# A change to a kernel

A Trainium2 kernel in Tile. Each change is traced through the code before it is run; then its result is given, and at the end why.

## The inputs

From the reference program:

~~~python
D_MODEL = 1024
BATCH = 1
SEQ = 1024
DEPTH = 2
GRID_W = 64
CTX_LEN = 256
HEAD = 64
D_RWKV = D_MODEL // 2
H_RWKV = D_RWKV // HEAD
D_CONV = D_MODEL // 4
D_FOUR = D_MODEL - D_RWKV - D_CONV
FOUR_GROUP = 64
G_FOUR = D_FOUR // FOUR_GROUP
LORA_W = 64
LORA_A = 64
LORA_G = 128
D_RWKV_IN = 3 * D_RWKV + 2 * LORA_W + 2 * LORA_A + LORA_G
RWKV_SPLITS = (D_RWKV, 2 * D_RWKV, 3 * D_RWKV, 3 * D_RWKV + LORA_W, 3 * D_RWKV + 2 * LORA_W,
               3 * D_RWKV + 2 * LORA_W + LORA_A, 3 * D_RWKV + 2 * LORA_W + 2 * LORA_A)
D_IN = D_RWKV_IN + 3 * D_CONV + D_FOUR
CONV_W = 3
N_GROUPS = 4
EXPERTS_PER_GROUP = 8
N_EXPERTS = N_GROUPS * EXPERTS_PER_GROUP
TOP_K = 2
D_EXPERT = D_MODEL // 2
MOE_BLOCK = 128
RMS_EPS = 1e-6
GN_EPS = 64e-5
kernel_name = "hybrid_rwkv7_shortconv_fourier_hmoe_dit"
_drawn_inputs = setup_inputs
def setup_inputs(seed: int = 0) -> dict:
    key = jax.random.key(seed)
    k = jax.random.split(key, 32)
    f32 = jnp.float32
    L, D = DEPTH, D_MODEL
    def nrm(i, shape, s):
        return jax.random.normal(k[i], shape, f32) * s
    return {
        "x": nrm(0, (BATCH, SEQ, D), 1.0),
        "c": nrm(1, (BATCH, D), 1.0),
        "ctx": nrm(2, (BATCH, CTX_LEN, D), 1.0),
        "c_ctx": nrm(3, (D,), 1.0),
        "ada_w": nrm(4, (L, D, 6 * D), 0.5 * D ** -0.5),
        "ada_b": nrm(5, (L, 6 * D), 0.02),
        "norm1_g": 1.0 + nrm(6, (L, D), 0.05),
        "norm2_g": 1.0 + nrm(7, (L, D), 0.05),
        "w_in": nrm(8, (L, D, D_IN), D ** -0.5),
        "mu_shift": jax.random.uniform(k[9], (L, D_RWKV_IN), f32),
        "decay_w0": jax.random.uniform(k[10], (L, 2, D_RWKV), f32, -6.0, -1.0),
        "decay_w2": nrm(11, (L, 2, LORA_W, D_RWKV), 0.5 * LORA_W ** -0.5),
        "iclr_a0": nrm(12, (L, 2, D_RWKV), 0.1),
        "iclr_a2": nrm(13, (L, 2, LORA_A, D_RWKV), 0.5 * LORA_A ** -0.5),
        "gate_g2": nrm(14, (L, LORA_G, D_RWKV), LORA_G ** -0.5),
        "k_k": 0.85 + nrm(15, (L, D_RWKV), 0.05),
        "k_a": 1.0 + nrm(16, (L, D_RWKV), 0.05),
        "r_k": nrm(17, (L, H_RWKV, HEAD), 0.1),
        "gn_w": 1.0 + nrm(18, (L, D_RWKV), 0.05),
        "gn_b": nrm(19, (L, D_RWKV), 0.02),
        "conv_w": nrm(20, (L, CONV_W, D_CONV), 0.5),
        "conv_gain": 1.0 + nrm(21, (L, D_CONV), 0.05),
        "four_gain": 1.0 + nrm(22, (L, D_FOUR), 0.05),
        "w_out": nrm(23, (L, D, D), D ** -0.5),
        "router_g_w": nrm(24, (L, D, N_GROUPS), D ** -0.5),
        "router_g_b": nrm(25, (L, N_GROUPS), 0.01),
        "router_e_w": nrm(26, (L, D, N_EXPERTS), D ** -0.5),
        "router_e_b": nrm(27, (L, N_EXPERTS), 0.01),
        "exp_gate": nrm(28, (L, N_EXPERTS, D, D_EXPERT), D ** -0.5),
        "exp_up": nrm(29, (L, N_EXPERTS, D, D_EXPERT), D ** -0.5),
        "exp_down": nrm(30, (L, N_EXPERTS, D_EXPERT, D), D_EXPERT ** -0.5),
        "final_g": 1.0 + nrm(31, (D,), 0.05),
    }
def setup_inputs(seed=0):
    import zlib
    import numpy as np
    out = dict(_drawn_inputs(seed))
    spreads = {}
    factors = {'decay_w2': 4.782,
     'iclr_a0': 5.141,
     'k_a': 2.698,
     'gn_w': 4.719,
     'gn_b': 7.865,
     'conv_gain': 3.537,
     'four_gain': 3.595,
     'router_g_b': 20.278,
     'router_e_b': 21.201,
     'norm2_g': 2.686}
    for name, (base, spread) in spreads.items():
        noise = np.random.default_rng([zlib.crc32(name.encode()), seed]).standard_normal(out[name].shape)
        drawn = base * np.exp(spread * noise) if base else spread * noise
        out[name] = __import__('jax').numpy.asarray(drawn.astype(out[name].dtype))
    for name, factor in factors.items():
        out[name] = (out[name] * factor).astype(out[name].dtype)
    return out
~~~

## The kernel

This version passes the check below. Parts that the changes do not touch are left out, as marked.

~~~python
import math
import numpy as np
import concourse.bass as bass
import concourse.tile as tile
import concourse.bacc as bacc
from concourse import mybir
F32 = mybir.dt.float32
F32R = mybir.dt.float32r
I32 = mybir.dt.int32
U32 = mybir.dt.uint32
AF = mybir.ActivationFunctionType
OP = mybir.AluOpType
AX = mybir.AxisListType
PSUM = bass.MemoryType.PSUM
DRAM = bass.MemoryType.DRAM
P = 128
D = 1024
L = 1024
LC = 256
T = L + LC
NT = T // P
KD = D // P
DEPTH = 2
# ... lines 24 to 27 left out
C = 64
# ... lines 29 to 34 left out
NL, NH, NW, N2 = 14, 16, 9, 4
PS1 = 3
HT, HC = T // 2, NCH // 2
Q = 32 * C + 32
U_ = 2 * Q
VOFF = {}
_o = 0
for _n, _w in (("g1", 8), ("mu", 15), ("w0", 8), ("a0", 8), ("kk", 4), ("ka", 4), ("rk", 4), ("gnw", 4),
               ("gnb", 4), ("cw", 6), ("cg", 2), ("fg", 2), ("g2", 8), ("ab", 48)):
    VOFF[_n] = (_o, _w)
    _o += _w
NV = _o
class K:
    def __init__(self, tc, a):
        self.tc, self.nc, self.a = tc, tc.nc, a
    def vec(self, n, i=0, w=None):
        o, ww = VOFF[n]
        return self.vt[:, o + i:o + i + (w or 1)]
    def ld(self, shape, dt):
        return self.sp.tile(shape, dt, name="ld", bufs=NL)
    def hl(self, shape, dt):
        return self.sp.tile(shape, dt, name="hl", bufs=NH)
    def wk(self, shape, dt):
        return self.sb.tile(shape, dt, name="wk", bufs=NW)
    def split(self, hi, lo, src, eng=None):
        nc = self.nc
        nc.scalar.activation(hi, src, AF.Copy)
        (eng or nc.vector).tensor_tensor(lo, src, hi.bitcast(F32), op=OP.subtract)
    def consts(self, pool):
        nc, a = self.nc, self.a
        self.ident = pool.tile([P, P], F32, name="ident")
        nc.sync.dma_start(self.ident, a["ident"])
# ... lines 67 to 80 left out
        self.mc = pool.tile([P, 16, 2], F32, name="mc")
        self.tri = pool.tile([P, P], F32, name="tri")
        nc.sync.dma_start(self.tri, a["tri"])
        self.tid = pool.tile([P, 2, NT], F32, name="tid")
        nc.sync.dma_start(self.tid[:, 0], a["tokid"])
        nc.vector.tensor_scalar(self.tid[:, 1], self.tid[:, 0], float(T + 1), None, op0=OP.add)
        nc.vector.tensor_scalar(self.tid[:, 0], self.tid[:, 0], 1.0, None, op0=OP.add)
        self.iob = pool.tile([P, 8], F32, name="iob")
        nc.vector.tensor_scalar(self.iob, self.io[:, 0:8], -1000.0, None, op0=OP.add)
        self.cc = pool.tile([P, KD, 2], F32, name="cc")
        cr = pool.tile([P, KD, 2], F32, name="cr")
# ... lines 92 to 142 stand in the diff
        ss = sp.tile([P, 1], F32, name="nrm_ss")
        nc.scalar.activation(sq, xt, AF.Square, accum_out=ss)
        sd = sp.tile([P, 1], F32, name="nrm_sd")
        nc.scalar.activation(sd, ss, AF.Sqrt, bias=self.eps[:, 0:1], scale=1.0 / n)
        r = sp.tile([P, 1], F32, name="nrm_r")
        nc.vector.reciprocal(r, sd)
        return r
    def begin(self, l):
        tc, nc = self.tc, self.nc
        self.hp = tc.alloc_tile_pool(name="hp", bufs=1, reuse_waits="tile")
        self.hh = self.hp.tile([P, KD, T], F32R, name="hh")
        self.hl_ = self.hp.tile([P, KD, T], F32R, name="hl")
# ... lines 155 to 157 left out
        self.vt = self.vts[l]
# ... lines 159 to 162 left out
    def weights(self, l, j):
        hp = self.hp
        wr = hp.tile([P, KD, P], F32, name="wr")
        self.nc.sync.dma_start(wr, self.a["w_in"][l, j])
        wh = hp.tile([P, KD, P], F32R, name="wh", bufs=2)
        wl = hp.tile([P, KD, P], F32R, name="wl", bufs=2)
        self.split(wh, wl, wr)
        return wh, wl
    def scales(self):
        nc = self.nc
        nc.vector.scalar_tensor_tensor(self.am, self.mc[:, 8:16], 1.0,
                                       self.vec("g1", 0, 8)[:, :, None].to_broadcast([P, 8, 2]),
                                       op0=OP.add, op1=OP.mult)
    def norm1(self, t0, xs):
        nc = self.nc
        n, w = len(xs), 1 if t0 < 2 else 0
        for k in range(KD):
            ps = self.n1p.tile([P, 512], F32, name="n1ps", bufs=4)
            for i, xn in enumerate(xs):
                nc.tensor.transpose(ps[:, i * P:(i + 1) * P], xn[:, k * P:(k + 1) * P], self.ident)
            hf = self.n1.tile([P, 512], F32, name="hf", bufs=3)
            if k % 2:
                nc.scalar.activation(hf[:, :n * P], ps[:, :n * P], AF.Identity, bias=self.mc[:, k, w:w + 1],
                                     scale=self.am[:, k, w:w + 1])
            else:
                nc.vector.tensor_scalar(hf[:, :n * P], ps[:, :n * P], self.am[:, k, w:w + 1],
                                        self.mc[:, k, w:w + 1], op0=OP.mult, op1=OP.add)
            sl = slice(t0 * P, (t0 + n) * P)
            self.split(self.hh[:, k, sl], self.hl_[:, k, sl], hf[:, :n * P], nc.gpsimd if k % 4 == 3 else None)
    def start(self, x):
        nc, tc = self.nc, self.tc
        self.begin(0)
        wp = tc.alloc_tile_pool(name="ad", bufs=2, side="right", reuse_waits="tile")
# ... lines 196 to 221 stand in the diff
    def inproj(self, l, last):
        nc, tc, a = self.nc, self.tc, self.a
        t0_, ns = (2, 1) if last else (0, 2)
        tl = slice(t0_ * P, T)
        hh, hl = self.hh, self.hl_
        sp = tc.alloc_tile_pool(name="ip", bufs=1, reuse_waits="tile")
        pp = tc.alloc_tile_pool(name="ipp", bufs=1, space=PSUM, reuse_waits="tile")
# ... lines 229 to 248 left out
        def project(j, ctx=True):
            wh, wl = self.pre.pop(j) if j in self.pre else self.weights(l, j)
            out = []
            for c0, n in NCK if ctx else NCK[1:]:
                ps = pp.tile([P, 512], F32, name="pb", bufs=7 - PS1)
                for k in range(KD):
                    for i, (w, h) in enumerate(((wh, hh), (wh, hl), (wl, hh))):
                        nc.tensor.matmul(ps[:, :n], w[:, k, :], h[:, k, c0:c0 + n], start=(k == 0 and i == 0),
                                         stop=(k == KD - 1 and i == 2))
                out.append((ps[:, :n], c0, n))
            return out
        def evac(dst, pieces, scale=1.0):
            for ps, c0, n in pieces:
                nc.scalar.activation(dst[:, c0:c0 + n], ps, AF.Copy, scale=scale)
        def times(dst, pieces):
            for ps, c0, n in pieces:
                nc.vector.tensor_tensor(dst[:, c0:c0 + n], dst[:, c0:c0 + n], ps, op=OP.mult)
        def shifted(j, name, bufs=1, ctx=True):
# ... lines 267 to 279 left out
            ts = slice(0, T) if ctx else slice(LC, T)
            nc.scalar.activation(z[:, ts], z[:, ts], AF.Copy, scale=om[:, j:j + 1])
            nc.vector.scalar_tensor_tensor(z[:, ts], zs[:, ts], self.vec("mu", j), z[:, ts], op0=OP.mult, op1=OP.add)
            return z
        def norms(p, k):
# ... lines 285 to 287 left out
            for t in range(NT):
                nc.tensor.matmul(ps[:, 2 * t:2 * t + 2], sq[:, t * P:(t + 1) * P], self.hsel2, start=True, stop=True)
            inv = sp.tile([P, NT, 2], F32, name="inv", bufs=2)
            invf = inv.rearrange("q t e -> q (t e)")
            nc.scalar.activation(invf, ps[:, :2 * NT], AF.Sqrt)
# ... lines 293 to 295 left out
        def heads(p, k, inv):
            kk = sp.tile([P, T], F32, name="kk")
            for t0 in range(0, NT, 4):
                n = min(4, NT - t0)
                ps = bank()
                for t in range(n):
                    for e in range(2):
                        nc.tensor.matmul(ps[64 * e:64 * e + 64, t * P:(t + 1) * P],
                                         inv[:, t0 + t, e:e + 1].to_broadcast([P, 64]), self.ident,
                                         start=True, stop=True)
                sl = slice(t0 * P, (t0 + n) * P)
# ... lines 307 to 311 left out
        def gates(p, hf, d, lw, la):
            t0 = hf * HT
            hs = slice(64 * d, 64 * d + 64)
            sg = sp.tile([P, HC, C], F32, name="sg")
            aa = sp.tile([P, HC, C], F32, name="aa")
            for i, (w, src, dst) in enumerate(((w2, lw, sg), (a2, la, aa))):
                for q in range(2):
                    ps = bank()
                    nc.tensor.matmul(ps[:, :320], w[hs, p * P:(p + 1) * P],
                                     src[hs, t0 + 320 * q:t0 + 320 * (q + 1)], start=True, stop=True)
                    nc.scalar.activation(flat(dst)[:, 320 * q:320 * (q + 1)], ps[:, :320], AF.Tanh,
                                         bias=wah[:, i, 4 * d + p:4 * d + p + 1], scale=0.5)
                nc.vector.tensor_scalar(dst, dst, 0.5, 0.5, op0=OP.mult, op1=OP.add)
            rev = slice(None, None, -1) if d else slice(None)
# ... lines 326 to 331 left out
        def factors(p, hf, d, r, k, kk, g, kds):
            aa, E, Ei = g
            rev = slice(None, None, -1) if d else slice(None)
# ... lines 335 to 344 left out
            lo, hi = slice(0, 64), slice(64, 128)
# ... lines 346 to 361 left out
        def attn(p, hf, d, ar, bk):
# ... lines 363 to 385 left out
            for c0, n in GR:
# ... lines 387 to 389 left out
                bt = sp.tile([P, 4, P], F32, name="bt", bufs=2)
# ... lines 391 to 393 left out
        def inverse(b, eng):
# ... lines 395 to 404 left out
            xt = sp.tile([P, 32, 32], F32, name="zt")
# ... lines 406 to 443 left out
                vt = sp.tile([P, 4, 2, C], F32, name="bt", bufs=2)
# ... lines 445 to 553 left out
        cs = sp.tile([P, 256], F32, name="kk")
# ... lines 555 to 564 left out
    def fourier2(self, last, sp, pp):
        nc, a = self.nc, self.a
        ns, nt = (1, 4) if last else (2, 5)
        xcs, st = [], {}
        def first():
# ... lines 570 to 575 left out
            st["xe"] = xe = sp.tile([1, 2, 256], F32, name="xe", bufs=1)
            nc.sync.dma_start(xe[:, :ns], self.xeD[:, :ns])
            st["alt"] = sp.tile([P, 2], F32, name="alt", bufs=1)
            nc.sync.dma_start(st["alt"], a["alt_c"])
            st["altr"] = sp.tile([1, 2, P], F32, name="altr", bufs=1)
            nc.sync.dma_start(st["altr"], a["alt_r"])
        def finish(ps_u, v, m, n=2):
            d = self.sb.tile([P, 2, 256], F32, name="s2", bufs=N2)
# ... lines 584 to 599 left out
        def middle(_):
# ... lines 601 to 612 left out
            st["mid"] = mid = sp.tile([P, 2, 2], F32, name="mid", bufs=1)
            for i in range(2):
                nc.vector.tensor_scalar(mid[:, :ns, i], ps[:, :ns, i], self.vec("fg", i), None, op0=OP.mult)
        SEGS = ((LC, L, (0, 1, 2, 3), "dft_l"), (0, LC, (4,), "dft_c"))
        def loads(s, lt):
            n = len(SEGS[s][2])
            dt = self.wk([P, 2, n, P], F32)
            nc.sync.dma_start(dt, a[SEGS[s][3]][lt])
            return dt
        def rows(s, lt, dt):
            s0, N, tiles, _ = SEGS[s]
# ... lines 624 to 633 left out
            pt = pp.tile([P, 2, 2, P], F32, name="pm")
# ... lines 635 to 637 left out
            last = lt == n - 1
# ... lines 639 to 647 left out
            t0 = s0 + lt * P
# ... lines 649 to 660 left out
    def scan(self, l, last, fill=()):
        nc, a = self.nc, self.a
        sp, pp = self.sp, self.pp
# ... lines 664 to 697 left out
        def values(d, n):
            VS = (self.hl if d else self.ld)([P, 2, 2, 4, C], F32)
            VSs[d, n] = VS
            t0 = 2 * seq[d][n] * C
# ... lines 702 to 751 left out
        def readout(t):
            tk = slice(t * P, (t + 1) * P)
            bufs = [self.ld([P, 2, 512], F32) for _ in range(2)]
            y, yb = (bufs[0][:, d].rearrange("q (e p d) -> q e p d", e=2, p=4) for d in range(2))
            for d, dst in ((0, y), (1, yb)):
                nc.sync.dma_start(dst.rearrange("q e p d -> q e (p d)"), self.yD[d][:, tk].rearrange("e q x -> q e x"))
            prs, vv = (bufs[1][:, i].rearrange("q (p t) -> q p t", p=4) for i in range(2))
            nc.sync.dma_start(prs, self.prD[:, :, tk].rearrange("p q t -> q p t"))
            nc.sync.dma_start(vv, self.vT[:, :, tk].rearrange("p q t -> q p t"))
            lg = sp.tile([P, P], F32, name="lg", bufs=2)
            nc.sync.dma_start(lg, self.lgT[:, tk])
            ot = self.ld([P, KD, P], F32)
            nc.sync.dma_start(ot[:, 4:], self.oT[4:, :, tk].rearrange("k q t -> q k t"))
            o = ot[:, 0:4]
            y, yb = (v.rearrange("q e p d -> q (e p) d") for v in (y, yb))
            nc.gpsimd.tensor_tensor(y, y, yb, op=OP.add)
# ... lines 768 to 770 left out
            nc.gpsimd.tensor_tensor(y, y, mean[:, :, None].to_broadcast([P, 8, C]), op=OP.subtract)
            nc.scalar.activation(yb, y, AF.Square)
            var = sp.tile([P, 8], F32, name="var", bufs=2)
            nc.vector.tensor_reduce(var, yb, AX.X, OP.add)
# ... lines 775 to 777 left out
            for e in range(2):
                nc.vector.tensor_tensor(yn[:, :, e, :], y[:, 4 * e:4 * e + 4, :],
                                        var[:, 4 * e:4 * e + 4, None].to_broadcast([P, 4, C]), op=OP.mult)
# ... lines 781 to 785 left out
            for p in range(4):
                nc.tensor.transpose(ps[:, p, :], bufs[0][:, 1, p * P:(p + 1) * P], self.ident)
# ... lines 788 to 821 left out
    def outproj(self, l, last, xin, xmid, hx, readout, route):
        nc, a = self.nc, self.a
        sp, pp = self.sp, self.pp
        def row(src):
            return src[None, :].to_broadcast([P, D])
        w = []
        def weights():
            for k in range(KD):
                wr = self.ld([P, D], F32)
                nc.sync.dma_start(wr, a["w_out"][l, k * P:(k + 1) * P, :])
                wk = [self.hl([P, D], F32R) for _ in range(2)]
                self.split(wk[0], wk[1], wr)
                w.append(wk)
        rw = sp.tile([P, KD, 36], F32, name="rw", bufs=1)
        nc.sync.dma_start(rw, a["router_w"][l])
        rb = sp.tile([P, 36], F32, name="rb", bufs=1)
        nc.sync.dma_start(rb, a["router_b"][l][None, :].to_broadcast([P, 36]))
        def modulation(w_):
            md = self.mod[l]
            g, s, n, c = (self.ld([P, D], F32) for _ in range(4))
            for v, src in ((g, md[w_, 2 * D:3 * D]), (s, md[w_, 3 * D:4 * D]), (n, md[w_, 4 * D:5 * D]),
# ... lines 843 to 846 left out
        def project(t, ot, md):
            tk = slice(t * P, (t + 1) * P)
            oo = [self.wk([P, KD, P], F32R) for _ in range(2)]
            self.split(oo[0], oo[1], ot, nc.gpsimd)
            xt = self.ld([P, D], F32)
            nc.sync.dma_start(xt, xin[tk, :])
            m = self.wk([P, D], F32)
            for n in range(2):
                fs = slice(n * 512, (n + 1) * 512)
                ps = pp.tile([P, 512], F32, name="pA", bufs=2)
                for k in range(KD):
                    for i, (o, w_) in enumerate(((0, 0), (0, 1), (1, 0))):
                        nc.tensor.matmul(ps, oo[o][:, k, :], w[k][w_][:, fs], start=(k == 0 and i == 0),
                                         stop=(k == KD - 1 and i == 2))
                nc.vector.tensor_tensor(m[:, fs], ps, md[0][:, fs], op=OP.mult)
                nc.vector.tensor_tensor(xt[:, fs], xt[:, fs], m[:, fs], op=OP.add)
            nc.sync.dma_start(xmid[tk, :], xt)
            ss = sp.tile([P, 1], F32, name="mean", bufs=2)
            nc.scalar.activation(m, xt, AF.Square, accum_out=ss)
            r = sp.tile([P, 1], F32, name="var", bufs=2)
            nc.scalar.activation(r, ss, AF.Sqrt, bias=self.eps[:, 0:1], scale=1.0 / D)
            nc.vector.reciprocal(r, r)
            nc.vector.scalar_tensor_tensor(m, xt, r, md[2], op0=OP.mult, op1=OP.mult)
            nc.gpsimd.tensor_tensor(m, m, md[1], op=OP.add)
            nc.sync.dma_start(hx[tk, :], m)
            return m
        def logits(t, h, i):
            hT = self.wk([P, KD, P], F32)
            for k4 in range(2):
                pt = pp.tile([P, 4, P], F32, name="pU", bufs=2)
                for k in range(4):
                    kk = k4 * 4 + k
                    nc.tensor.transpose(pt[:, k, :], h[:, kk * P:(kk + 1) * P], self.ident)
                nc.scalar.activation(hT[:, k4 * 4:k4 * 4 + 4], pt, AF.Copy)
            pr = pp.tile([P, 36], F32, name="pm")
            for k in range(KD):
                nc.tensor.matmul(pr, hT[:, k, :], rw[:, k, :], start=(k == 0), stop=(k == KD - 1))
            if i == 0:
                self.lgt = sp.tile([P, 2, 36], F32, name="lgt", bufs=2)
            nc.vector.tensor_tensor(self.lgt[:, i], pr, rb, op=OP.add)
# ... lines 887 to 900 stand in the diff
            ots[t] = readout(t)
        for j, pair in enumerate(pairs):
            if j == 0 or pairs[j - 1] == (0, 1):
                md = modulation(1 if pair == (0, 1) else 0)
# ... lines 905 to 912 stand in the diff
                    if prev[2] == 1:
                        route(pairs[j - 1], self.lgt)
                prev = (t, h, i)
        logits(*prev)
        route(pairs[-1], self.lgt)
    NOV = 18
    def router(self, last, R):
        nc, a = self.nc, self.a
        sp, pp = self.sp, self.pp
        V = nc.vector
        NOV = self.NOV
        def tl(shape, name, dt=F32, bufs=1):
            return self.sb.tile([P] + shape, dt, name="rt_" + name, bufs=bufs)
        S, ids = tl([32], "S"), tl([32], "ids")
        V.memset(S, 0.0)
        V.memset(ids, 0.0)
        ra, ea = tl([2, NT, 1], "ra"), tl([2, NT, 1], "ea")
        io, tri, iob = self.io, self.tri, self.iob
        n = 2
        def bc(v, w):
            return v.to_broadcast([P, n, w])
        def onehot(vals, w, pre):
# ... lines 935 to 938 left out
            ib = iob[:, None, 0:w].to_broadcast([P, n, w])
# ... lines 940 to 944 left out
        def route(pair, lg):
# ... lines 946 to 953 left out
            V.tensor_tensor(le4, Ex.rearrange("q t (g j) -> q t j g", g=4),
                            goh[:, :, None, :].to_broadcast([P, n, 8, 4]), op=OP.mult)
# ... lines 956 to 961 left out
            for c, oh in enumerate((oh1, oh2)):
                V.tensor_tensor(M[:, c].rearrange("q t (g j) -> q t g j", g=4),
                                goh[:, :, :, None].to_broadcast([P, n, 4, 8]),
                                oh[:, :, None, :].to_broadcast([P, n, 4, 8]), op=OP.mult)
# ... lines 966 to 995 left out
            for i, t in enumerate(pair):
                V.tensor_copy(R["gate"][:, t, 0:1], den[:, i])
                V.tensor_tensor(R["gate"][:, t, 1:2], den[:, i], ed[:, i], op=OP.mult)
            for c in range(2):
                t2 = tl([n, 32], "t2", bufs=2)
                V.tensor_tensor(t2, M[:, c], io[:, None, 0:32].to_broadcast([P, n, 32]), op=OP.mult)
                e = tl([n, 1], "e", bufs=2)
                V.tensor_reduce(e, t2, AX.X, OP.add)
                for i, t in enumerate(pair):
                    V.tensor_copy(ea[:, c, t], e[:, i])
                    V.tensor_copy(ra[:, c, t], r[:, c, i])
        def rows(dst_g, dst_s, val, w):
# ... lines 1008 to 1016 left out
        def primary():
            rows(R["gat"][:, 0:NE], R["sca"][:, 0:NE], ids, 32)
        def finish():
            t0 = 2 if last else 0
            m = NT - t0
# ... lines 1022 to 1028 left out
            V.tensor_tensor(c9, cnt[:, :, None].to_broadcast([P, 32, 9]), thr[:, None, :].to_broadcast([P, 32, 9]),
# ... lines 1030 to 1038 left out
            V.tensor_copy(R["nov"], oe[0:1, 31:32])
            xq = tl([NOV, 32], "xq")
            V.tensor_tensor(xq, oe[:, None, :].to_broadcast([P, NOV, 32]),
                            io[:, 0:NOV, None].to_broadcast([P, NOV, 32]), op=OP.is_le)
            xs = tl([NOV], "xs")
            V.tensor_reduce(xs, xq, AX.X, OP.add)
            V.tensor_scalar(xs, xs, 31.0, None, op0=OP.min)
            V.tensor_copy(R["ovx"], xs[0:1, :])
            pid = pp.tile([P, NOV], F32, name="pl")
            for c in range(2):
                r, e = ra[:, c, t0:], ea[:, c, t0:]
                b9 = tl([m, 9], "b9")
                V.tensor_tensor(b9, r.to_broadcast([P, m, 9]), thr[:, None, :].to_broadcast([P, m, 9]), op=OP.is_ge)
# ... lines 1052 to 1054 left out
                V.tensor_tensor(eq, e.to_broadcast([P, m, 32]), io[:, None, 0:32].to_broadcast([P, m, 32]), op=OP.is_equal)
                V.tensor_tensor(eq, eq, os_[:, None, :].to_broadcast([P, m, 32]), op=OP.mult)
# ... lines 1057 to 1062 left out
                for i in range(m):
                    ro = tl([P], "ro", bufs=2)
                    V.tensor_scalar(ro, io, b[:, i], None, op0=OP.is_equal)
                    bo = tl([32], "bo", bufs=2)
                    V.tensor_scalar(bo[:, :NOV], io[:, 0:NOV], o[:, i], self.tid[:, c, t0 + i:t0 + i + 1],
                                    op0=OP.is_equal, op1=OP.mult)
                    nc.tensor.matmul(pid, ro, bo[:, :NOV], start=(c == 0 and i == 0), stop=(c == 1 and i == m - 1))
            val = tl([NOV], "val")
# ... lines 1071 to 1077 stand in the diff
        for xg in xgs:
            nc.gpsimd.memset(xg, 0.0)
        PIECES = [("exp_gate", 2), ("exp_up", 2)] * 4 + [("exp_down", 1)] * 4
        class Expert:
            pass
        def load(x):
            e = x.e
            for i, (name, kh) in enumerate(PIECES):
                src = a[name][l, e] if isinstance(e, int) else a[name][l, bass.ds(e, 1)].rearrange("o d f -> (o d) f")
                h = i // 2 if i < 8 else i - 8
                w = self.ld([P, kh, src.shape[1]], F32)
                nc.sync.dma_start(w, src.rearrange("(k q) f -> q k f", q=P)[:, h * kh:(h + 1) * kh, :])
                x.ws.append(w)
                yield
        def expert(e, gat, sca, xg, nxt=None):
            x = Expert()
            x.e, x.xg, x.sca, x.nxt, x.ws = e, xg, sca, nxt, []
            x.load = load(x)
            nc.gpsimd.indirect_dma_start(out=xg, out_offset=None, in_=hx,
# ... lines 1097 to 1099 left out
        def cut(x, i):
            w = x.ws[i]
            hi, lo = (self.hl(list(w.shape), F32R) for _ in range(2))
            self.split(hi, lo, w, nc.gpsimd if i in (3, 9) else None)
            if x.nxt is not None:
                next(x.nxt.load)
            return hi, lo
        def turn(x):
            x.xT = [self.wk([P, KD, P], F32R) for _ in range(2)]
            for k4 in range(2):
                pt = pp.tile([P, 4, P], F32, name=("pm", "pl")[k4])
                for k in range(4):
                    kk = k4 * 4 + k
                    nc.tensor.transpose(pt[:, k, :], x.xg[:, kk * P:(kk + 1) * P], self.ident)
                self.split(x.xT[0][:, k4 * 4:k4 * 4 + 4], x.xT[1][:, k4 * 4:k4 * 4 + 4], pt)
# ... lines 1115 to 1117 left out
        def up(x, h):
            gw, uw = cut(x, 2 * h), cut(x, 2 * h + 1)
            for k in range(2):
                kk = 2 * h + k
                for o, w in ((x.g, gw), (x.u, uw)):
                    for i, (xi, wi) in enumerate(PASS):
                        nc.tensor.matmul(o, x.xT[xi][:, kk, :], w[wi][:, k, :], start=(kk == 0 and i == 0),
                                         stop=(kk == KD - 1 and i == 2))
        def act(x):
            x.s = self.sb.tile([P, 512], F32, name="s2", bufs=N2)
# ... lines 1128 to 1130 left out
        def down(x):
            pt = pp.tile([P, 4, P], F32, name="pm")
            for f in range(4):
                nc.tensor.transpose(pt[:, f, :], x.s[:, f * P:(f + 1) * P], self.ident)
            h = self.wk([P, 2, 4, P], F32R)
            self.split(h[:, 0], h[:, 1], pt)
            y = [pp.tile([P, 512], F32, name="pA", bufs=2) for _ in range(2)]
            for f in range(4):
                dw = cut(x, 8 + f)
                for i, (hi_, wi) in enumerate(PASS):
# ... lines 1141 to 1143 left out
            o = self.wk([P, D], F32)
            for n in range(2):
                nc.scalar.activation(o[:, n * 512:(n + 1) * 512], y[n], AF.Copy)
            nc.gpsimd.indirect_dma_start(out=yb, out_offset=bass.IndirectOffsetOnAxis(ap=x.sca, axis=0), in_=o,
                                         in_offset=None, bounds_check=2 * T - 1, oob_is_err=False)
        def slot(e):
            return expert(e, R["gat"][:, e:e + 1], R["sca"][:, e:e + 1], xgs[e % 2])
        x = slot(0)
        for _ in x.load:
            pass
# ... lines 1154 to 1156 left out
        for e in range(NE):
# ... lines 1158 to 1160 left out
            if x.nxt is not None:
                turn(x.nxt)
                x.nxt.nxt = slot(e + 2) if e + 2 < NE else None
                up(x.nxt, 0)
            down(x)
# ... lines 1166 to 1171 stand in the diff
            ix = []
            for n in ("gat", "sca"):
                idx = sp.tile([P, 1], I32, name="idx" + n, bufs=1)
                nc.vector.tensor_copy(idx, R[n][:, bass.ds(i + NE, 1)])
                ix.append(idx)
            x = expert(ex, ix[0], ix[1], xgs[0])
            for _ in x.load:
                pass
            turn(x)
            for h in range(4):
# ... lines 1182 to 1188 stand in the diff
        if not last:
            self.scales()
        def row(src, n):
            r = sb.tile([P, D], F32, name=f"xg{n}", bufs=1)
            nc.sync.dma_start(r, src[None, :].to_broadcast([P, D]))
# ... lines 1194 to 1200 stand in the diff
            if not last and t == 2:
# ... lines 1202 to 1210 stand in the diff
            nc.scalar.activation(y0, y0, AF.Copy, scale=R["gate"][:, t, 0:1])
            nc.vector.scalar_tensor_tensor(y0, y1, R["gate"][:, t, 1:2], y0, op0=OP.mult, op1=OP.add)
            nc.gpsimd.tensor_tensor(y0, y0, rw_[w], op=OP.mult)
            nc.vector.tensor_tensor(xt, xt, y0, op=OP.add)
            ss = sp.tile([P, 1], F32, name="ss")
            nc.scalar.activation(y1, xt, AF.Square, accum_out=ss)
            r = sp.tile([P, 1], F32, name="r")
            nc.scalar.activation(r, ss, AF.Sqrt, bias=self.eps[:, 0:1], scale=1.0 / D)
            nc.vector.reciprocal(r, r)
            if last:
                nc.vector.scalar_tensor_tensor(xt, xt, r, fg, op0=OP.mult, op1=OP.mult)
                nc.sync.dma_start(xout[(t - 2) * P:(t - 1) * P, :], xt)
                continue
# ... lines 1224 to 1230 stand in the diff
    k = np.arange(n)
    ang = 2 * np.pi * ((k[:, None] * k[None, :]) % n) / n
    return (np.cos(ang) * scale), (np.sin(ang) * scale)
def host(inputs):
    f = lambda v: np.ascontiguousarray(np.asarray(v), dtype=np.float32)
    I = {k: np.asarray(v) for k, v in inputs.items()}
    A = {}
    A['x0'] = f(np.concatenate([I['ctx'][0], I['x'][0]], 0))
    A['cc'] = f(np.stack([I['c'][0], I['c_ctx']], -1).reshape(8, 128, 2).transpose(1, 0, 2))
    A['ada_w'] = f(I['ada_w']); A['ada_b'] = f(I['ada_b'])
# ... lines 1241 to 1247 left out
    col(I['ada_b'])
# ... lines 1249 to 1254 left out
    A['ident'] = np.eye(128, dtype=np.float32)
# ... lines 1256 to 1267 left out
def host2(A, inputs):
    f = lambda v: np.ascontiguousarray(np.asarray(v), dtype=np.float32)
    I = {k: np.asarray(v) for k, v in inputs.items()}
# ... lines 1271 to 1274 left out
    ab = -1.0 * (s < t)
    for d in range(2):
        if d == 0: rb, ak, rk = s <= t, s < t, s <= t
        else: rb, ak, rk = s + t <= 63, s + t > 63, s >= t
        m[0:64, d, 0] = np.concatenate([ab, rb], 1); m[64:, d, 0] = np.concatenate([ak, rk], 1)
        m[0:64, d, 1] = np.concatenate([ak, rk], 1); m[64:, d, 1] = np.concatenate([ab, rb], 1)
# ... lines 1281 to 1284 left out
    I = {k: np.asarray(v) for k, v in inputs.items()}
# ... lines 1286 to 1296 left out
def trace(tc, a, out):
# ... lines 1298 to 1300 left out
    def dram(name, shape):
        return dp.tile(shape, F32, name=name)
    k.mod = [dram(f"mod{l}", [2, 6 * D]) for l in range(DEPTH)]
# ... lines 1304 to 1309 left out
    k.oT = dram("oT", [KD, P, T])
# ... lines 1311 to 1315 left out
    xs = [a["x0"], dram("x1", [T, D])]
    xmid, hx = dram("xmid", [T, D]), dram("hx", [T, D])
    yb = dram("yb", [2 * T, D])
    cp = tc.alloc_tile_pool(name="const", bufs=1)
    k.consts(cp)
    vts = []
    for l in range(DEPTH):
        vts.append(cp.tile([P, NV], F32, name=f"vt{l}"))
        nc.sync.dma_start(vts[l], a["vecs"][l])
    nb = NE + k.NOV
    k.vts = vts
    R = {"gate": cp.tile([P, NT, 2], F32, name="gate"), "gat": cp.tile([P, nb], I32, name="gat"),
         "sca": cp.tile([P, nb], I32, name="sca"), "nov": cp.tile([1, 1], I32, name="nov"),
         "ovx": cp.tile([1, k.NOV], I32, name="ovx")}
    k.start(xs[0])
    for l in range(DEPTH):
        last = l == DEPTH - 1
        k.inproj(l, last)
        k.sb = tc.alloc_tile_pool(name="v", bufs=2, side="right", reuse_waits="tile")
        k.sp = tc.alloc_tile_pool(name="w", bufs=2, reuse_waits="tile")
# ... lines 1336 to 1342 stand in the diff
        readout = k.scan(l, last, fill)
# ... lines 1344 to 1357 stand in the diff
            k.begun()
        k.sb.release()
    cp.release()
    dp.release()
def kernel(**inputs):
    from concourse.bass_utils import run_bass_kernel_spmd
# ... lines 1364 to 1366 left out
    for n, v in A.items():
        arrays[f"in_{n}"] = v
        args[n] = nc.dram_tensor(f"in_{n}", v.shape, mybir.dt.from_np(v.dtype), kind="ExternalInput").ap()
    out = nc.dram_tensor("out_y", (L, D), F32, kind="ExternalOutput").ap()
# ... lines 1371 to 1373 left out
    return np.asarray(r.results[0]["out_y"]).reshape(1, L, D)
~~~

## The check

Each version is built for the chip and then run in the instruction-level simulator with its race detector on. The run must end, and the outputs must be finite and agree with the reference within bounds. A version can fail by a data race, a semaphore race, a deadlock, NaN or inf, wrong values, a read of memory that it has not written, or a refusal by the build. The simulator fills memory that was never written with NaN and refuses most reads of bytes that still belong to an earlier tile. Tile gives a tile its slot at its first write; tiles of one tag take their slots in the order in which the code first writes them, while other ready work may be reordered; a deadlock over slots is found when the kernel is built.

## Change 1, to the kernel above

~~~diff
--- before.py
+++ after.py
@@ -92,51 +92,43 @@
         nc.sync.dma_start(cr, a["cc"])
         nc.scalar.activation(self.cc, cr, AF.Sigmoid)
         nc.vector.tensor_tensor(self.cc, self.cc, cr, op=OP.mult)
-    def ada(self, l, c0, n, acc, wt, ps):
-        nc, a = self.nc, self.a
-        b = self.vts[l][:, VOFF["ab"][0] + c0 // P:VOFF["ab"][0] + c0 // P + n, None].to_broadcast([P, n, 2])
-        for k in range(KD):
-            w = wt()
-            nc.sync.dma_start(w, a["ada_w"][l, k * P:(k + 1) * P, c0:c0 + n * P])
-            pt = ps()[:, :2 * n].rearrange("p (q s) -> p q s", s=2)
-            for q in range(n):
-                nc.tensor.matmul(pt[:, q], w[:, q * P:(q + 1) * P], self.cc[:, k, :], start=True, stop=True)
-            nc.vector.tensor_tensor(acc, acc if k else b, pt, op=OP.add)
-            yield
-    def ada_rows(self, l, c0, wt, bt, ps):
+    def ada(self, l, c0, n, kn, wt, bt, ps, dst=None):
         nc, a = self.nc, self.a
         st = {}
-        def loads(k2):
+        part = lambda q: slice(32 * q, 32 * q + 2)
+        def loads(i):
             ws = []
-            for k in (2 * k2, 2 * k2 + 1):
+            for k in range(i * kn, (i + 1) * kn):
                 ws.append(wt())
-                nc.sync.dma_start(ws[-1], a["ada_w"][l, k * P:(k + 1) * P, c0:c0 + 1024])
-            if k2 == KD // 2 - 1:
+                nc.sync.dma_start(ws[-1], a["ada_w"][l, k * P:(k + 1) * P, c0:c0 + n * 512])
+            if (i + 1) * kn == KD:
                 st["b"] = bt()
-                for q in range(2):
+                for q in range(n):
                     cs = slice(c0 + q * 512, c0 + (q + 1) * 512)
-                    nc.sync.dma_start(st["b"][32 * q:32 * q + 2, :], a["ada_b"][l, cs][None, :].to_broadcast([2, 512]))
+                    nc.sync.dma_start(st["b"][part(q), :], a["ada_b"][l, cs][None, :].to_broadcast([2, 512]))
             return ws
-        def work(k2, ws):
-            if k2 == 0:
+        def work(i, ws):
+            if i == 0:
                 st["ps"] = ps()
-            for i, w in enumerate(ws):
-                k = 2 * k2 + i
-                for q in range(2):
-                    nc.tensor.matmul(st["ps"][32 * q:32 * q + 2, :], self.cc[:, k, :], w[:, q * 512:(q + 1) * 512],
+            for k, w in enumerate(ws, i * kn):
+                for q in range(n):
+                    nc.tensor.matmul(st["ps"][part(q), :], self.cc[:, k, :], w[:, q * 512:(q + 1) * 512],
                                      start=(k == 0), stop=(k == KD - 1))
-            if k2 == KD // 2 - 1:
-                for q in range(2):
-                    rows = slice(32 * q, 32 * q + 2)
-                    b = st["b"][rows, :]
-                    nc.vector.tensor_tensor(b, st["ps"][rows, :], b, op=OP.add)
-                    nc.sync.dma_start(self.mod[l][:, c0 + q * 512:c0 + (q + 1) * 512], b)
-        return [(lambda k2=k2: loads(k2), lambda ws, k2=k2: work(k2, ws)) for k2 in range(KD // 2)]
-    def mod_rows(self, l, c0, n, acc, b, ps):
-        nc = self.nc
-        nc.tensor.transpose(ps[:2 * n, :P], acc.rearrange("p q s -> p (q s)"), self.ident)
-        nc.scalar.activation(b[:2 * n, :P], ps[:2 * n, :P], AF.Copy)
-        nc.scalar.dma_start(self.mod[l][:, c0:c0 + n * P].rearrange("s (q j) -> q s j", j=P), b[:2 * n, :P])
+            if (i + 1) * kn < KD:
+                return
+            b = st["b"]
+            for q in range(n):
+                nc.vector.tensor_tensor(b[part(q), :], st["ps"][part(q), :], b[part(q), :], op=OP.add)
+                if dst is None:
+                    nc.sync.dma_start(self.mod[l][:, c0 + q * 512:c0 + (q + 1) * 512], b[part(q), :])
+            if dst is not None:
+                for q in range(n):
+                    pt = ps()
+                    for j in range(4):
+                        nc.tensor.matmul(pt[:, 2 * j:2 * j + 2], b[part(q), j * P:(j + 1) * P],
+                                         self.ident[part(q), part(q)], start=True, stop=True)
+                    nc.vector.tensor_copy(dst[:, 4 * q:4 * q + 4].rearrange("p q s -> p (q s)"), pt[:, :8])
+        return [(lambda i=i: loads(i), lambda ws, i=i: work(i, ws)) for i in range(KD // kn)]
     def norm_tile(self, xt, sp, n=D):
         nc = self.nc
         sq = sp.tile([P, n], F32, name="nrm_sq")
@@ -196,26 +188,25 @@
         pp = tc.alloc_tile_pool(name="adp", bufs=1, space=PSUM, reuse_waits="tile")
         w_a = lambda: wp.tile([P, 1024], F32, name="w", bufs=6)
         p_a = lambda: pp.tile([P, 512], F32, name="ps", bufs=2)
-        macc = wp.tile([P, 24, 2], F32, name="macc", bufs=1)
+        b_a = lambda: wp.tile([P, 512], F32, name="b", bufs=2)
+        mc = [f for i in range(2) for f in self.ada(0, i * D, 2, 1, w_a, b_a, p_a, self.mc[:, 8 * i:8 * i + 8])]
         xs = []
-        mc = [s for i in range(2) for s in [self.ada(0, i * D, 8, self.mc[:, 8 * i:8 * i + 8], w_a, p_a)]]
         for t in range(NT):
             xt = wp.tile([P, D], F32, name="xt", bufs=NT)
             nc.sync.dma_start(xt, x[t * P:(t + 1) * P, :])
             r = self.norm_tile(xt, wp)
             nc.vector.tensor_scalar(xt, xt, r, None, op0=OP.mult)
             xs.append(xt)
-            for _ in range(2):
-                next(mc[t // 4], None) if t < 8 else None
+            for loads, work in mc[2 * t:2 * t + 2]:
+                work(loads())
         self.scales()
         for j in (12, 13):
             self.pre[j] = self.weights(0, j)
         for t0, n in ((0, 2), (2, 4), (6, 4)):
             self.norm1(t0, xs[t0:t0 + n])
-        for q in (0, 8, 16):
-            for _ in self.ada(0, 2 * D + q * P, 8, macc[:, q:q + 8], w_a, p_a):
-                pass
-        self.mod_rows(0, 2 * D, 24, macc, w_a(), p_a())
+        for c0 in range(2 * D, 5 * D, D):
+            for loads, work in self.ada(0, c0, 2, 1, w_a, b_a, p_a):
+                work(loads())
         for p in (pp, wp):
             p.release()
         self.begun()
@@ -887,14 +878,9 @@
         pairs = ([] if last else [(0, 1)]) + [(5, 6), (4, 7), (3, 8), (2, 9)]
         w_a = lambda: self.sb.tile([P, 512], F32, name="s2", bufs=N2)
         p_a = lambda: pp.tile([P, 512], F32, name="pl")
-        macc = sp.tile([P, 8, 2], F32, name="macc", bufs=1)
-        def modulate():
-            for c0, acc in [] if last else [(0, self.mc), (4 * D, macc)]:
-                for q in range(0, acc.shape[1], 4):
-                    yield from self.ada(l + 1, c0 + q * P, 4, acc[:, q:q + 4], w_a, p_a)
-            if not last:
-                self.mod_rows(l + 1, 4 * D, 8, macc, w_a(), p_a())
-        adas = modulate()
+        adas = [] if last else [f for c0, dst in [(i * 512, self.mc[:, 4 * i:4 * i + 4]) for i in range(4)] +
+                                [(4 * D, None), (4 * D + 512, None)]
+                                for f in self.ada(l + 1, c0, 1, 1, w_a, w_a, p_a, dst)]
         ots, md, prev = {}, None, None
         weights()
         for t in pairs[0]:
@@ -905,8 +891,9 @@
             for i, t in enumerate(pair):
                 if j + 1 < len(pairs):
                     ots[pairs[j + 1][i]] = readout(pairs[j + 1][i])
-                for _ in range(6):
-                    next(adas, None)
+                for loads, work in adas[:5]:
+                    work(loads())
+                del adas[:5]
                 h = project(t, ots.pop(t), md)
                 if prev:
                     logits(*prev)
@@ -1071,7 +1058,7 @@
             V.tensor_copy(val, pid)
             rows(R["gat"][:, NE:], R["sca"][:, NE:], val, NOV)
         return route, primary, finish
-    def experts(self, l, hx, yb, R, finish):
+    def experts(self, l, hx, yb, R, finish, xmid, t0):
         nc, tc, a = self.nc, self.tc, self.a
         sp, pp = self.sp, self.pp
         xgs = [self.sb.tile([P, D], F32, name=f"xg{i}", bufs=1) for i in range(2)]
@@ -1166,6 +1153,7 @@
             x = x.nxt
             if e == 2:
                 finish()
+        xts = [self.residual(xmid, t) for t in range(t0, t0 + 4)]
         nov = nc.values_load(R["nov"], min_val=0, max_val=self.NOV)
         with tc.For_i(0, nov, 1) as i:
             ex = nc.values_load(R["ovx"][0:1, bass.ds(i, 1)], min_val=0, max_val=NE - 1)
@@ -1182,7 +1170,12 @@
                 up(x, h)
             act(x)
             down(x)
-    def combine(self, l, last, xmid, yb, R, xout):
+        return xts
+    def residual(self, xmid, t):
+        xt = self.wk([P, D], F32)
+        self.nc.sync.dma_start(xt, xmid[t * P:(t + 1) * P, :])
+        return xt
+    def combine(self, l, last, xmid, yb, R, xout, xts):
         nc, a = self.nc, self.a
         sp, sb = self.n1, self.sb
         rw_ = {}
@@ -1194,7 +1187,7 @@
             return r
         fg = row(a["final_g"], 1) if last else None
         xs, t0 = [], 2 if last else 0
-        for t in range(t0, NT):
+        for t in range(2 if last else 0, NT):
             w = 1 if t < 2 else 0
             if w not in rw_:
                 rw_[w] = row(self.mod[l][w, 5 * D:6 * D], w)
@@ -1202,9 +1195,8 @@
                 for j in (12, 13):
                     self.pre[j] = self.weights(l + 1, j)
             tk = slice(t * P, (t + 1) * P)
-            xt = sp.tile([P, D], F32, name="xt", bufs=3)
-            nc.sync.dma_start(xt, xmid[tk, :])
-            y0 = self.wk([P, D], F32)
+            xt = xts.pop(0) if xts else self.residual(xmid, t)
+            y0 = sp.tile([P, D], F32, name="y0", bufs=5)
             nc.sync.dma_start(y0, yb[t * P:(t + 1) * P, :])
             y1 = sp.tile([P, D], F32, name="y1", bufs=3)
             nc.sync.dma_start(y1, yb[T + t * P:T + (t + 1) * P, :])
@@ -1224,7 +1216,7 @@
             nc.sync.dma_start(xout[tk, :], xt)
             nc.vector.tensor_scalar(y0, xt, r, None, op0=OP.mult)
             xs.append(y0)
-            if t in (1, 5, 9):
+            if t % 2:
                 self.norm1(t0, xs)
                 t0, xs = t + 1, []
 def dft(n, scale):
@@ -1336,7 +1328,7 @@
         k.pp = tc.alloc_tile_pool(name="wp", bufs=1, space=PSUM, reuse_waits="tile")
         f = k.fourier2(last, k.sp, k.pp)
         r = [x for ll, c0 in [(l, 5 * D)] + ([] if last else [(l + 1, 2 * D), (l + 1, 3 * D)])
-             for x in k.ada_rows(ll, c0, lambda: k.wk([P, 1024], F32), lambda: k.sb.tile([P, 512], F32, name="s2", bufs=N2),
+             for x in k.ada(ll, c0, 2, 2, lambda: k.wk([P, 1024], F32), lambda: k.sb.tile([P, 512], F32, name="s2", bufs=N2),
                                  lambda: k.pp.tile([P, 512], F32, name="pA", bufs=2))]
         m = -(-len(r) // len(f))
         fill = [x for i, y in enumerate(f) for x in [y] + r[m * i:m * i + m]]
@@ -1344,14 +1336,14 @@
         route, primary, finish = k.router(last, R)
         k.outproj(l, last, xs[l], xmid, hx, readout, route)
         primary()
-        k.experts(l, hx, yb, R, finish)
+        xts = k.experts(l, hx, yb, R, finish, xmid, 2 if last else 0)
         k.pp.release()
         k.sp.release()
         if last:
             k.n1 = tc.alloc_tile_pool(name="n1", bufs=2, reuse_waits="tile")
         else:
             k.begin(l + 1)
-        k.combine(l, last, xmid, yb, R, out if last else xs[1])
+        k.combine(l, last, xmid, yb, R, out if last else xs[1], xts)
         if last:
             k.n1.release()
         else:
~~~

### Trace

1. The hunks in order.
- `ada` and `ada_rows` merge into one `ada(l, c0, n, kn, wt, bt, ps, dst)` in row form; `mod_rows` goes. With `dst`, row results are turned to columns by matmuls against `self.ident[part(q), part(q)]`, then copied to `self.mc`.
- `start`: new SBUF tag "b" (bufs 2) in pool "ad"; `macc` goes; PSUM tag "ps" (bufs 2) now holds accumulators and `pt`.
- `outproj`: `adas` is a list of (loads, work); tag "s2" (N2 = 4) holds weights and bias; PSUM tag "pl".
- `outproj` loop: five steps per tile in place of six.
- `experts`: four `residual` tiles of tag "wk" (NW = 9) loaded from `xmid` before `tc.For_i`, returned.
- `combine`: `xt` moves to "wk"; `y0` moves to tag "y0" (bufs 5) in `n1`; `norm1` every two tiles.
- `trace`: `k.ada(ll, c0, 2, 2, ...)`, and the passing of `xts`.

2. Values of `ada`. The matmul `st["ps"][part(q), :]` takes `self.cc[:, k, :]` as [128, 2] stationary and 512 moving columns, giving [2, 512] at partitions 0:2 or 32:34. q = 0 and q = 1 both use `start=(k == 0)` in one bank. The Trainium skill, "PSUM — Partial Sum Buffer", states that groups in different quadrants of one bank are independent, so neither start clears the other. The add has one PSUM input and one SBUF input, both starting at partition 32q. For the fill call, n = 2, kn = 2: `enumerate(ws, i * kn)` gives k = 0,1 then 2,3 up to 6,7, the bias loads at i = 3, and the stores match the old `ada_rows` slices.

3. The `dst` path. `b[part(q), j*P:(j+1)*P]` is [2, 128] stationary, and `ident[32q:32q+2, 32q:32q+2]` is a 2×2 identity on the same partitions, so `pt[p, 2j+s] = b[s, j*128+p]`. The copy puts `pt[:, :8]` into `dst[:, 4q:4q+4]` as (q s), which gives `mc[p, 8i+4q+j, s]` = column c0 + 512q + 128j + p for condition s, the layout `scales` and `norm1` read. All 8 copied columns are written. q = 0 and q = 1 are different row tiles; does a bank take both at once? Each q calls `pt = ps()` anew. With two slots the accumulator holds A, `pt` for q = 0 takes B, and `pt` for q = 1 takes A once both adds have read it. A slot is reused only after its VectorE readers, so the two writes sit in separate tiles.

4. `start` by hand. `mc` has 2 × 8 = 16 steps. t = 0 runs `mc[0:2]`, t = 3 finishes the first call, t = 7 runs `mc[14:16]`, t = 8 and 9 slice empty lists. All 16 columns of `self.mc` are written before `self.scales()`. Then `range(2*D, 5*D, D)` writes `mod[0]` columns 2D to 5D, the range the old 24 blocks covered; 5D to 6D comes from the fill. Each "w" and "b" tile is read within its own call, so these rotations drain.

5. `outproj` counts. Six calls of KD // 1 = 8 steps make 48. For l = 0 there are 5 pairs, 10 tiles, 5 steps each, 50 ≥ 48; the last tile runs 3. `self.mc` columns 0 to 15 and `mod[1]` 4D to 5D are all written. At step 7 the weight and bias make two live "s2" tiles of four.

6. PSUM tag "pl" in `outproj`. `p_a` names no bufs and pool "wp" has `bufs=1`, so one bank serves the tag. The accumulator is now held over 8 steps, across up to two tiles' `project`, `logits` and `route`. In the final step, `pt` first needs the slot at its matmul; the accumulator's last reader is the add, which comes earlier in the code and does not need `pt`, so that hand-over completes. Would another "pl" tile be first written while the accumulator is open? It would need the only slot while the accumulator's later matmuls follow in code. `logits` uses "pU" and "pm", `project` uses "pA". The PSUM lines of `readout` (781 to 785) and of `route` (966 to 995) are left out, so their tags cannot be read.

7. The residual tiles and "wk". After the static expert loop, four `self.wk([P, D])` tiles are written from `xmid`, which `project` stored for every t read here (0 to 3 for l = 0, 2 to 5 for the last layer). They stay live until `combine`, after the loop. Inside `tc.For_i`, `turn` takes two "wk" tiles (`x.xT`), `down` takes `h` and `o`: four per trip. The total is 4 + 4 = 8 of NW = 9. The `xT` tiles are also released after `up`, before `h` is written. Slots come from the free pool at first write, so five free slots cover the body's four tiles, and no body tile has to wait for a residual tile whose readers lie after the loop. Lines 1115 to 1117 and 1128 to 1130 are left out; the printed uses show `x.g`, `x.u` as matmul outputs and `x.s` under "s2". The choice of four tiles fits within nine with one spare.

8. Pool lifetime. `xts` live in `k.sb`, which is released only after `combine`; `k.pp.release()` and `k.sp.release()` do not touch them. Nothing in `experts` writes `xmid`.

9. `combine` by hand. For l = 0, t = 0 to 3 pop `xts`, t = 4 to 9 call `residual`. Each `xt` is last read by the store and `tensor_scalar(y0, xt, r, ...)` in its own trip. `y0` is held in `xs` for two trips at most, against five slots. `t % 2` gives `norm1` calls at t0 = 0, 2, 4, 6, 8 with n = 2; `w = 1 if t0 < 2` picks the context condition only for tiles 0 and 1, and `hh` columns 0 to 1279 are all covered. For the last layer, t = 2 to 5 pop `xts`, and `continue` skips `norm1`.

10. Space. In `n1`, "xt" (3 × 4 KiB) goes and "y0" (5 × 4 KiB) comes: 8 KiB more per partition, while `hh` and `hl_` (2 × 40 KiB) are live after `begin(l + 1)`. In "ad", "b" adds 2 × 2 KiB and `macc` frees 192 bytes. The other tags of these pools stand partly in left-out lines, so no total can be formed; overflow is possible, not shown.

11. Weighing. No step shows a fault certain on every schedule. The open risks, in order of being met at the build: the 8 KiB growth in `n1`, a second "pl" user in unprinted lines, and the "wk" count inside the dynamic loop. The riskiest new access is the four residual tiles held across `tc.For_i`, closed by `NW = 9` against 4 held plus 4 in the body. The forecast is a pass, with a build refusal for space or a slot deadlock as the alternatives.

Verdict before the run: it passes the check (chance of passing: 57 in 100).

### Result

The version passed the check.

## Why change 1 passed

A near version failed with a data race:

~~~text
PsumBankConflict: PSUM bank conflict (core 0): PE WRITE(ps_222) and the earlier PE WRITE(ps_222) both use PSUM bank 5, partitions 0-31, and nothing orders them: the earlier instruction is PE instruction #28 and engine PE is only synchronized with PE instructions through #24. PSUM collision: two Tensor Engine matmuls from different row tiles (stationary operands at SBUF partitions 0 and 32, tiling mode 32x128) write the same PSUM bank quadrant (partitions 0-127 and 0-127) without ordering. The PE array runs different row tiles of one tiling mode concurrently; on trn2 this is NRT error 1004 (PSUM_COLLISION) at 4 or more fp32 columns per matmul and silently wrong sums at 1-2 columns.
[cut]
~~~

From that version to this one (the hunks that bear on the fault; 8 others are left out):

~~~diff
--- before.py
+++ after.py
@@ -123,11 +123,10 @@
                     nc.sync.dma_start(self.mod[l][:, c0 + q * 512:c0 + (q + 1) * 512], b[part(q), :])
             if dst is not None:
-                pt = ps()
                 for q in range(n):
+                    pt = ps()
                     for j in range(4):
-                        m = 4 * q + j
-                        nc.tensor.matmul(pt[:, 2 * m:2 * m + 2], b[part(q), j * P:(j + 1) * P],
+                        nc.tensor.matmul(pt[:, 2 * j:2 * j + 2], b[part(q), j * P:(j + 1) * P],
                                          self.ident[part(q), part(q)], start=True, stop=True)
-                nc.vector.tensor_copy(dst.rearrange("p q s -> p (q s)"), pt[:, :8 * n])
+                    nc.vector.tensor_copy(dst[:, 4 * q:4 * q + 4].rearrange("p q s -> p (q s)"), pt[:, :8])
         return [(lambda i=i: loads(i), lambda ws, i=i: work(i, ws)) for i in range(KD // kn)]
     def norm_tile(self, xt, sp, n=D):
~~~

The weakest place is the `dst` path of `ada` as `start` calls it, with n = 2. Its matmuls take `b[part(q), j * P:(j + 1) * P]` as the stationary operand, at SBUF partition 0 for q = 0 and 32 for q = 1. These are different row tiles, and each writes PSUM partitions 0 to 127.

The rule comes from the message and from the Trainium skill, "PSUM — Partial Sum Buffer": two TensorE writes from different row tiles of one tiling mode must not use one bank quadrant unordered, even on disjoint columns.

The near version called `pt = ps()` once, before `for q in range(n):`, and wrote `pt[:, 2 * m:2 * m + 2]` for m = 0 to 7, so columns 0 to 15 of one tile came from both row tiles. The message matches: both writes are to `ps_222`, with "stationary operands at SBUF partitions 0 and 32".

This version moves `pt = ps()` inside the q loop. Tag "ps" has `bufs=2`, each tile is one bank, and a slot is reused only after the VectorE reads of its previous tile. The accumulating matmuls share a bank across q too, but their operands all start at partition 0 and their outputs lie in different quadrants. In `outproj`, n = 1, so one row tile writes. The chip itself: not run.

The trace in hindsight. Step 3 decided it: it asked whether two row tiles write one bank and closed the question with `pt = ps()` inside the q loop, the line the near version lacked. Step 11 named the residual tiles as riskiest; the near run points at the `pt` matmuls instead.

Steps 6, 7 and 10 rested on left-out lines, and the remark in step 7 that four tiles fit "with one spare" assumed no unprinted "wk" user. The pass settles these doubts for the build and simulator: no slot deadlock over "pl" or "wk", and the 8 KiB growth in `n1` fits.

To carry over. When a change adds matmuls of one tiling mode whose stationary operands start at different 32-partition offsets and whose outputs cover the same PSUM partitions, check that each row tile writes its own PSUM tile, or that a wait or an explicit drain orders them. Disjoint columns of one bank do not separate them.
